# A change to a kernel

A Trainium2 kernel in Tile. Each change is traced through the code before it is run; then its result is given, and at the end why.

## The inputs

From the reference program:

~~~python
D_MODEL = 1024
BATCH = 1
SEQ = 512
DEPTH = 2
DEC_BATCH = 8
DEC_SEQ = 1
PAST_LEN = 1024
PAGE_SIZE = 128
N_A = DEPTH // 2
N_B = DEPTH - N_A
MEM_TOKENS = 256
MEM_HEADS = 4
MEM_W = D_MODEL // 4
MEM_HD = MEM_W // MEM_HEADS
MIX_MAIN = D_MODEL - MEM_W
RET_HEADS = 6
RET_HD = MIX_MAIN // RET_HEADS
RET_CHUNK = 128
SWA_HEADS = 12
SWA_KV_HEADS = 4
SWA_HD = MIX_MAIN // SWA_HEADS
WINDOW = 128
D_FF = 4 * D_MODEL
EPS = 1e-6
kernel_name = 'yoco_retention_swa_sink_memory_decoder'
F32 = jnp.float32
_drawn_inputs = setup_inputs
def setup_inputs(seed: int = 0) -> dict:
    key = jax.random.key(seed)
    ks = jax.random.split(key, 24)
    nrm = lambda k, shape, s: s * jax.random.normal(k, shape, jnp.float32)
    gain = lambda k, shape: 1.0 + 0.02 * jax.random.normal(k, shape, jnp.float32)
    return {
        'x_prompt': nrm(ks[0], (BATCH, SEQ, D_MODEL), 1.0),
        'x_sample': nrm(ks[1], (DEC_BATCH, DEC_SEQ, D_MODEL), 1.0),
        'cache_mem_k': nrm(ks[2], (DEPTH, DEC_BATCH, MEM_TOKENS, MEM_HEADS, MEM_HD), 1.0),
        'cache_mem_v': nrm(ks[3], (DEPTH, DEC_BATCH, MEM_TOKENS, MEM_HEADS, MEM_HD), 1.0),
        'state_ret': nrm(ks[4], (N_A, DEC_BATCH, RET_HEADS, RET_HD, RET_HD), 0.3),
        'cache_swa_k': nrm(ks[5], (DEC_BATCH, WINDOW, SWA_KV_HEADS, SWA_HD), 1.0),
        'cache_swa_v': nrm(ks[6], (DEC_BATCH, WINDOW, SWA_KV_HEADS, SWA_HD), 1.0),
        'mem_prompt': nrm(ks[7], (BATCH, MEM_TOKENS, D_MODEL), 1.0),
        'norm_mix': gain(ks[8], (DEPTH, D_MODEL)),
        'w_in_a': nrm(ks[9], (N_A, D_MODEL, 4 * MIX_MAIN + MEM_W), D_MODEL ** -0.5),
        'w_out_a': nrm(ks[10], (N_A, MIX_MAIN + MEM_W, D_MODEL), (MIX_MAIN + MEM_W) ** -0.5),
        'w_in_b': nrm(ks[11], (N_B, D_MODEL, MIX_MAIN + MEM_W), D_MODEL ** -0.5),
        'w_out_b': nrm(ks[12], (N_B, MIX_MAIN + MEM_W, D_MODEL), (MIX_MAIN + MEM_W) ** -0.5),
        'attn_sinks': nrm(ks[13], (N_B, SWA_HEADS), 1.0),
        'norm_mem': gain(ks[14], (DEPTH, D_MODEL)),
        'w_mem_kv': nrm(ks[15], (DEPTH, D_MODEL, 2 * MEM_W), D_MODEL ** -0.5),
        'norm_kv': gain(ks[16], (D_MODEL,)),
        'w_kv': nrm(ks[17], (D_MODEL, 2 * SWA_KV_HEADS * SWA_HD), D_MODEL ** -0.5),
        'norm_mlp': gain(ks[18], (DEPTH, D_MODEL)),
        'w_up': nrm(ks[19], (DEPTH, D_MODEL, D_FF), D_MODEL ** -0.5),
        'w_down': nrm(ks[20], (DEPTH, D_FF, D_MODEL), D_FF ** -0.5),
        'norm_final': gain(ks[21], (D_MODEL,)),
    }
def setup_inputs(seed=0):
    import zlib
    import numpy as np
    out = dict(_drawn_inputs(seed))
    spreads = {}
    factors = {'attn_sinks': 2.854, 'norm_mem': 2.773, 'norm_kv': 7.772, 'norm_final': 7.513}
    for name, (base, spread) in spreads.items():
        noise = np.random.default_rng([zlib.crc32(name.encode()), seed]).standard_normal(out[name].shape)
        drawn = base * np.exp(spread * noise) if base else spread * noise
        out[name] = jnp.asarray(drawn.astype(out[name].dtype))
    for name, factor in factors.items():
        out[name] = (out[name] * factor).astype(out[name].dtype)
    return out
~~~

## The kernel

This version passes the check below. Parts that the changes do not touch are left out, as marked.

~~~python
import math
from contextlib import ExitStack, contextmanager
import numpy as np
import concourse.bacc as bacc
import concourse.bass as bass
import concourse.tile as tile
from concourse import mybir
from concourse.bass_utils import run_bass_kernel_spmd
F32 = mybir.dt.float32
F32R = mybir.dt.float32r
I32 = mybir.dt.int32
AF = mybir.ActivationFunctionType
ALU = mybir.AluOpType
AX = mybir.AxisListType
P = 128
D = 1024
KT = D // P
T = 512
NB = 8
TT = T + NB
HALF = TT // 2
MEM = 256
RH = 6
NCH = T // P
SH = 12
FFG = 8
FK = 4
EPS = 1e-6
NEG = -1e30
DK = P ** -0.5
SCALE = 64 ** -0.5
RS = -8192.0
def alibi_slopes(n):
    def pow2(m):
        start = 2.0 ** (-8.0 / m)
        return [start ** (i + 1) for i in range(m)]
    if math.log2(n).is_integer():
        s = pow2(n)
    else:
        c = 2 ** int(math.floor(math.log2(n)))
        s = pow2(c) + pow2(2 * c)[0::2][: n - c]
    return np.asarray(s, np.float32)
SLOPES = alibi_slopes(SH)
LOG_G = np.log1p(-(2.0 ** (-5.0 - np.arange(RH)))).astype(np.float32)
G1 = [float(x) for x in np.exp(LOG_G)]
GC = [float(x) for x in np.exp(np.float32(P) * LOG_G)]
def head_of(blk, half):
    return 6 * (blk // 3) + 3 * half + blk % 3
GAINS = ("mix0", "mix1", "mem0", "mem1", "kv", "mlp0", "mlp1", "final")
def constants():
    idx = np.arange(P, dtype=np.float32)
    diff = idx[None, :] - idx[:, None]
    dec = np.where(diff >= 0, np.exp(np.maximum(diff, 0)[None] * LOG_G[:, None, None]), 0.0)
    wq = np.exp((idx + 1.0)[None, :] * LOG_G[:, None])
    dist = idx[:, None] + P - np.arange(2 * P, dtype=np.float32)[None, :]
    sb = np.zeros((P, P + 1), np.float32)
    msk = np.zeros((P, 2, P), np.float32)
    for j in range(4):
        for h in range(SH):
            sb[32 * j + h] = -SLOPES[h] * (P - np.arange(P + 1, dtype=np.float32))
    for b in range(NB):
        msk[b, b // 4, 32 * (b % 4):32 * (b % 4) + 32] = 1.0
    groups = {
        "c": {"ident": np.eye(P), "ones": np.ones((P, 1))},
        "ca": {"decay": (dec * DK).transpose(1, 0, 2), "wq": np.broadcast_to(wq[None], (P, RH, P)),
               "wk": np.exp((P - 1.0 - idx)[:, None] * LOG_G[None, :]) * DK},
        "cb": {"nd": np.where((dist >= 0) & (dist <= P), -dist, NEG), "sbias": sb, "msk": msk},
    }
    return {g: {n: np.ascontiguousarray(a, np.float32).reshape(P, -1) for n, a in c.items()} for g, c in groups.items()}
CONSTS = constants()
def build(tc, d, o):
    nc = tc.nc
    with ExitStack() as ctx:
        pool = lambda name, bufs, **kw: ctx.enter_context(tc.tile_pool(name=name, bufs=bufs, **kw))
# ... lines 75 to 78 left out
        sp = pool("sp", 2)
        banks = dict(mm=3, ws=2, wt=2, ot=1)
        pp = pool("pp", 1, space=bass.MemoryType.PSUM)
        now = {}
        @contextmanager
        def phase(name, **tags):
            with tc.tile_pool(name=name, bufs=1) as w:
                now["w"], now["tags"] = w, tags
                yield
        def ps(name, role):
            return pp.tile([P, 512], F32, name=name, tag=role, bufs=banks[role])
        def half(name, dt=F32, shape=None):
            return hp.tile(shape or [P, 4, TT], dt, name=name, tag="half")
        def blk(name, shape=None, tag="blk"):
            return now["w"].tile(shape or [P, TT], F32, name=name, tag=tag, bufs=now["tags"][tag])
        def ld(name, shape):
            return blk(name, shape, "ld")
        def small(name, shape, tag=None):
            return sp.tile(shape, F32, name=name, tag=tag or name)
        f = lambda ap: ap.bitcast(F32)
        v2 = lambda ap: ap.rearrange("p (a b) -> p a b", a=2)
        class Pair:
            def __init__(self, name):
                self.name, self.t = name, {}
            def _at(self, part, kt):
                k = part, kt // 4
                if k not in self.t:
                    self.t[k] = half(f"{self.name}{part}{kt // 4}", F32R)
                return self.t[k][:, kt % 4, :]
            def hi(self, kt, sl=slice(0, TT), rows=slice(0, P)):
                return self._at("h", kt)[rows, sl]
            def lo(self, kt, sl=slice(0, TT), rows=slice(0, P)):
                return self._at("l", kt)[rows, sl]
            def put(self, kt, src, sl=slice(0, TT), rows=slice(0, P)):
                nc.scalar.copy(out=self.hi(kt, sl, rows), in_=src)
                nc.vector.tensor_sub(out=self.lo(kt, sl, rows), in0=src, in1=f(self.hi(kt, sl, rows)))
        gains = cp.tile([P, len(GAINS), KT], F32, name="gains")
        sinks = cp.tile([P, SH + 1], F32, name="sinks")
        qdm = cp.tile([P, 2, NB, 32], F32, name="qdm")
        x = [cp.tile([P, TT], F32, name=f"x{i}") for i in range(KT)]
        nc.sync.dma_start(out=gains, in_=d["gains"])
        idle = cp.tile([P, 512], mybir.dt.bfloat16, name="idle")
        nc.vector.memset(idle, 0.0)
        t = ps("idle", "ot")
        for _ in range(10):
# ... lines 124 to 127 left out
        def const(group, get):
            n = sum(a.shape[1] for a in CONSTS[group].values())
            t = get([P, n], F32, name=group)
            nc.sync.dma_start(out=t, in_=d[group])
            out, i = [], 0
            for a in CONSTS[group].values():
                out.append(t[:, i:i + a.shape[1]])
                i += a.shape[1]
            return out
        ident, ones = const("c", cp.tile)
        def gain(name, kt):
            return gains[:, GAINS.index(name), kt:kt + 1]
        def chunk(src, n, name, get=wp.tile):
            raw = wp.tile([P, n], F32, name=f"{name}r", tag="wr")
            wh = get([P, n], F32R, name=f"{name}h", tag="wh")
            wl = get([P, n], F32R, name=f"{name}l", tag="wl")
            def fill(s=slice(0, n)):
                nc.sync.dma_start(out=raw[:, s], in_=src[:, s])
                nc.scalar.copy(out=wh[:, s], in_=raw[:, s])
                nc.vector.tensor_sub(out=wl[:, s], in0=raw[:, s], in1=f(wh[:, s]))
            return (wh, wl), fill
        def weights(*args, **kw):
            w, fill = chunk(*args, **kw)
            fill()
            return w
        halves = [slice(i * HALF, i * HALF + HALF) for i in range(2)]
        def product(t, w, act, b, s, order, nb, k):
            wh, wl = w
            for kt in order:
                ws = slice((kt * nb + b) * P, (kt * nb + b + 1) * P)
                for m, (w, a) in enumerate(((wh, act.hi), (wh, act.lo), (wl, act.hi))):
                    nc.tensor.matmul(t, w[:, ws], a(kt, halves[s]), start=kt == k[0] and m == 0, stop=kt == k[-1] and m == 2)
        def project(src, act, name, order=range(KT), nb=1):
            w = weights(src, len(order) * nb * P, name)
            for b in range(nb):
                for s, ts in enumerate(halves):
                    t = ps(f"{name}{b}{s}", "mm")[:, :HALF]
                    product(t, w, act, b, s, order, nb, order)
                    yield b, ts, t
        def split(a, kt, g):
            nc.scalar.mul(out=a.hi(kt), in_=x[kt], mul=gain(g, kt))
            nc.vector.scalar_tensor_tensor(
                out=a.lo(kt), in0=x[kt], scalar=gain(g, kt), in1=f(a.hi(kt)), op0=ALU.mult, op1=ALU.subtract)
        def split_gain(name, g):
            a = Pair(name)
            for kt in range(KT):
                split(a, kt, g)
            return a
        def rsqrt(out, v):
            n = list(v.shape)
            j, u, t = (small(f"rq{i}", n) for i in "jut")
            nc.vector.tensor_scalar(out=j.bitcast(I32), in0=v.bitcast(I32), scalar1=1, scalar2=None,
                                    op0=ALU.arith_shift_right)
            nc.vector.tensor_scalar(out=u.bitcast(I32), in0=j.bitcast(I32), scalar1=-1.0, scalar2=float(0x5F3759DF),
                                    op0=ALU.mult, op1=ALU.add)
            c = 1.0
            for i in range(3):
# ... lines 185 to 190 left out
        class Rms:
            def __init__(self, n, cw, name, tag):
                self.n, self.cw, self.name, self.tag = n, cw, name, tag
                self.acc = blk(f"{name}acc", [P, n], tag)
            def add(self, kt, src, eng=None):
                sq = self.acc if kt == 0 else blk(f"{self.name}sq{kt}", [P, self.n], self.tag)
                nc.scalar.square(out=sq, in_=src)
                if kt:
                    (eng or (nc.vector if kt == KT - 1 else nc.gpsimd)).tensor_add(out=self.acc, in0=self.acc, in1=sq)
            def finish(self):
                n, cw, name = self.n, self.cw, self.name
                nch = n // cw
                t = ps(f"{name}ms", "ot")
                for i in range(nch):
                    nc.tensor.matmul(t[:cw, i:i + 1], self.acc[:, i * cw:i * cw + cw], ones[:, 0:1], start=True, stop=True)
                v, y = small(f"rv{nch}", [cw, nch]), small(f"ry{nch}", [cw, nch])
                nc.vector.tensor_scalar(out=v, in0=t[:cw, 0:nch], scalar1=1.0 / D, scalar2=EPS, op0=ALU.mult, op1=ALU.add)
                rsqrt(y, v)
                r = rp.tile([P, n], F32, name=f"{name}r", tag="rms")
                per = 512 // cw
                for i in range(0, nch, per):
                    k = min(per, nch - i)
                    t = ps(f"{name}mt{i}", "wt")
                    for m in range(k):
                        nc.tensor.transpose(t[:, m * cw:m * cw + cw], y[:, i + m:i + m + 1].to_broadcast([cw, P]),
                                            ident[:cw, :cw])
                    nc.scalar.copy(out=r[:, i * cw:(i + k) * cw], in_=t[:, :k * cw])
                return y, r
        def rms(name, tag="blk"):
            m = Rms(TT, TT // 5, name, tag)
            for kt in range(KT):
                m.add(kt, x[kt])
            return m
        def evac(out, ts, t, r, scale=1.0):
            nc.vector.scalar_tensor_tensor(out=out[:, ts], in0=t, scalar=scale / RS, in1=r[:, ts], op0=ALU.mult, op1=ALU.mult)
        def normed(m, jobs):
            r = m.finish()[1]
            for out, scale in jobs:
                nc.vector.scalar_tensor_tensor(out=out, in0=out, scalar=scale / RS, in1=r, op0=ALU.mult, op1=ALU.mult)
            return r
        def first(m, jobs):
            for src, act, name, out in jobs:
                for _, ts, t in project(src, act, name):
                    nc.scalar.copy(out=out[:, ts], in_=t)
            return normed(m, [(j[-1], 1.0) for j in jobs])
        def residual(mb, ts, t):
            nc.vector.tensor_add(out=x[mb][:, ts], in0=t, in1=x[mb][:, ts])
        memkv, memx, ca, cb = {}, {}, {}, {}
        def mem_load():
            t = half("memx", shape=[P, KT, MEM])
            nc.sync.dma_start(out=t, in_=d["memT"])
            memx["x"] = [t[:, kt, :] for kt in range(KT)]
        def mem_rms():
            m = Rms(MEM, P, "mem", "qkv")
            for kt in range(KT):
                m.add(kt, memx["x"][kt])
            rt, r = m.finish()
            memx["rt"] = cp.tile([P, 2], F32, name="mem_rt")
            memx["r"] = cp.tile([P, MEM], F32, name="mem_r")
            nc.vector.tensor_scalar(out=memx["rt"], in0=rt, scalar1=1.0 / RS, scalar2=None, op0=ALU.mult)
            nc.vector.tensor_scalar(out=memx["r"], in0=r, scalar1=1.0 / RS, scalar2=None, op0=ALU.mult)
        def mem_kv(l):
            mh = half(f"mh{l}", F32R, [P, KT, MEM])
            ml = half(f"ml{l}", F32R, [P, KT, MEM])
            for kt in range(KT):
                if kt == KT // 2:
                    yield
                g, m = gain(f"mem{l}", kt), memx["x"][kt]
                nc.scalar.mul(out=mh[:, kt, :], in_=m, mul=g)
                nc.vector.scalar_tensor_tensor(
                    out=ml[:, kt, :], in0=m, scalar=g, in1=f(mh[:, kt, :]), op0=ALU.mult, op1=ALU.subtract)
            kT = cp.tile([P, 2, MEM], F32, name=f"memk{l}")
            v = cp.tile([P, 2, MEM], F32, name=f"memv{l}")
            for mb in range(2):
                wh, wl = weights(d["w_mem_kv"][l, mb], KT * P, f"wmk{l}{mb}")
                t = ps(f"memk{l}{mb}", "mm")[:, :MEM]
                for kt in range(KT):
                    ws = slice(kt * P, kt * P + P)
                    for m, (w, a) in enumerate(((wh, mh), (wh, ml), (wl, mh))):
                        nc.tensor.matmul(t, w[:, ws], a[:, kt, :], start=kt == 0 and m == 0, stop=kt == KT - 1 and m == 2)
                nc.vector.tensor_mul(out=kT[:, mb, :], in0=t, in1=memx["r"])
                yield
            for i in range(2):
                wh, wl = weights(d["w_mem_kv"][l, 2 + i], KT * P, f"wmv{l}{i}")
                t = ps(f"memv{l}{i}", "mm")[:, :2 * P].rearrange("p (s e) -> p s e", s=2)
                for s in range(2):
                    ms = slice(s * P, s * P + P)
                    for kt in range(KT):
                        ws = slice(kt * P, kt * P + P)
                        for m, (a, w) in enumerate(((mh, wh), (ml, wh), (mh, wl))):
                            nc.tensor.matmul(t[:, s, :], a[:, kt, ms], w[:, ws],
                                             start=kt == 0 and m == 0, stop=kt == KT - 1 and m == 2)
                for s in range(2):
                    nc.scalar.mul(out=v[:, s, i * P:i * P + P], in_=t[:, s, :], mul=memx["rt"][:, s:s + 1])
                yield
            nc.gpsimd.dma_start(out=o["mem_k"][l], in_=kT)
            nc.gpsimd.dma_start(out=o["mem_v"][l], in_=v)
            memkv[l] = (kT, v)
        def mem_attention(l, qm, out):
            kT, v = memkv[l]
            for bl in range(2):
                for hh in range(2):
                    r = slice(64 * hh, 64 * hh + 64)
                    p = [blk(f"p{l}{bl}{hh}{qp}", [P, 2, MEM], "wp") for qp in range(2)]
                    for qp in range(2):
                        s = ps(f"ms{l}{bl}{hh}{qp}", "ws").rearrange("p (b m) -> p b m", b=2)
                        for b in range(2):
                            q0 = (2 * qp + b) * P
                            nc.tensor.matmul(s[:, b, :], qm[bl][r, q0:q0 + P], kT[r, bl, :], start=True, stop=True)
                        nm, sm, ri = (small(n, [P, 2]) for n in ("nm", "sm", "ri"))
                        nc.vector.tensor_reduce(out=nm, in_=s, axis=AX.X, op=ALU.max, negate=True)
                        for b in range(2):
                            nc.scalar.activation(out=p[qp][:, b, :], in_=s[:, b, :], func=AF.Exp,
                                                 bias=nm[:, b:b + 1], accum_out=sm[:, b:b + 1])
                        nc.vector.reciprocal(out=ri, in_=sm)
                        for b in range(2):
                            pb = p[qp][:, b, :]
                            nc.vector.tensor_scalar(out=pb, in0=pb, scalar1=ri[:, b:b + 1], scalar2=None, op0=ALU.mult)
                    pv = ps(f"mo{l}{bl}{hh}", "ot")
                    for mh in range(2):
                        t = ps(f"mt{l}{bl}{hh}{mh}", "wt")
                        for qb in range(NCH):
                            nc.tensor.transpose(t[:, qb * P:qb * P + P], p[qb // 2][:, qb % 2, mh * P:mh * P + P], ident)
                        pT = blk(f"mpT{l}{bl}{hh}{mh}", [P, T], "wpT")
                        (nc.scalar.copy if mh else nc.vector.tensor_copy)(out=pT, in_=t)
                        nc.tensor.matmul(pv[r, :], v[:, mh, (2 * bl + hh) * 64:(2 * bl + hh) * 64 + 64], pT,
                                         start=mh == 0, stop=mh == 1)
                    out.put(6 + bl, pv[r, :], slice(0, T), r)
                    yield
        def mem_sample(l, qm, out):
            for bl in range(2):
                for hh in range(2):
                    r = slice(64 * hh, 64 * hh + 64)
                    nc.vector.tensor_copy(out=qdm[r, bl, :, 2 * bl + hh], in_=qm[bl][r, T:TT])
            for g in range(2):
                s = ps(f"ss{l}{g}", "ws")[:, 0:MEM]
                for j in range(4):
                    kc = ld(f"kc{l}{g}{j}", [P, 2, MEM])
                    nc.sync.dma_start(out=kc, in_=d["mem_k"][l, :, 4 * g + j])
                    for bl in range(2):
                        nc.tensor.matmul(s[32 * j:32 * j + 32, :], qdm[:, bl, 4 * g + j, :], kc[:, bl, :],
                                         start=bl == 0, stop=bl == 1, tile_position=(0, 32 * j))
                p = blk(f"sp{l}{g}", [P, MEM], "wp")
                nm, sm, ri = (small(n, [P, 1]) for n in ("snm", "ssm", "sri"))
                nc.vector.tensor_reduce(out=nm, in_=s, axis=AX.X, op=ALU.max, negate=True)
                nc.scalar.activation(out=p, in_=s, func=AF.Exp, bias=nm, accum_out=sm)
                nc.vector.reciprocal(out=ri, in_=sm)
                nc.vector.tensor_scalar(out=p, in0=p, scalar1=ri, scalar2=None, op0=ALU.mult)
                t = ps(f"st{l}{g}", "wt")[:, 0:MEM]
                for mh in range(2):
                    nc.tensor.transpose(t[:, mh * P:mh * P + P], p[:, mh * P:mh * P + P], ident)
                pT = blk(f"spT{l}{g}", [P, 2, P], "wpT")
                nc.vector.tensor_copy(out=pT.rearrange("p a b -> p (a b)"), in_=t)
                ov = ps(f"sv{l}{g}", "ot")[:, 0:MEM]
                for j in range(4):
                    vc = ld(f"vc{l}{g}{j}", [P, 2, MEM])
                    nc.sync.dma_start(out=vc, in_=d["mem_v"][l, :, 4 * g + j])
                    for mh in range(2):
                        nc.tensor.matmul(ov[32 * j:32 * j + 32, :], pT[:, mh, 32 * j:32 * j + 32], vc[:, mh, :],
                                         start=mh == 0, stop=mh == 1, tile_position=(0, 32 * j))
                osb = blk(f"so{l}{g}", [P, MEM], "wp")
                nc.scalar.copy(out=osb, in_=ov)
                tv = ps(f"sx{l}{g}", "wt")[:, 0:MEM].rearrange("p (l j c) -> p l j c", l=2, j=4)
                for bl in range(2):
                    nc.tensor.transpose(tv[:, bl], osb[:, bl * P:bl * P + P], ident)
                res = small("mres", [P, 2, 4])
                for bl in range(2):
                    for hh in range(2):
                        r = slice(64 * hh, 64 * hh + 64)
                        nc.vector.tensor_copy(out=res[r, bl, :], in_=tv[r, bl, :, 2 * bl + hh])
                for bl in range(2):
                    out.put(6 + bl, res[:, bl, :], slice(T + 4 * g, T + 4 * g + 4))
                yield
        def retention(h, q, k, v, out):
# ... lines 365 to 367 left out
                t = ps(f"rt{h}{i}", "wt")
# ... lines 369 to 378 left out
            t = ps(f"rs{h}", "ws")
# ... lines 380 to 385 left out
            t = ps(f"rk{h}", "ws")
            for n in range(NCH):
                nc.tensor.matmul(t[:, n * P:n * P + P], ktok[:, n, :], vtok[:, n, :], start=True, stop=True)
            S = blk(f"S{h}", [P, NCH, P], "wpT")
# ... lines 390 to 398 left out
                t = ps(f"rb{h}{g}", "wt").rearrange("p (b e) -> p b e", e=P)
# ... lines 400 to 409 left out
            NG = NCH + 2
# ... lines 411 to 433 left out
            tx, ty = ps(f"rx{h}", "wt"), ps(f"ry{h}", "wt")
# ... lines 435 to 437 left out
            nc.vector.tensor_copy(out=out[:, T:TT].rearrange("p (g j) -> p g j", g=2),
                                  in_=ty[:, 0:2 * P].rearrange("p (g j c) -> p g j c", g=2, j=4)[:, :, :, 0])
        def win_pair(kb, q, kT, vt, out, role):
            for qb in range(NCH):
                qs = slice(qb * P, qb * P + P)
                k0 = 0 if qb else P
                nk = 2 * P - k0
                ks = slice((qb - 1) * P + k0, qb * P + P)
                ot = ps(f"wo{kb}{qb}", "ot")
                for hh in range(2):
                    r = slice(64 * hh, 64 * hh + 64)
                    g = 2 * kb + hh
                    s = [ps(f"ws{g}{qb}{i}", role if i else "ws").rearrange("p (b m) -> p b m", b=2) for i in range(2)]
                    sv = [s[i // 2][:, i % 2, k0:] for i in range(3)]
                    for i in range(3):
                        nc.tensor.matmul(sv[i], q[3 * kb + i][r, qs], kT[r, ks], start=True, stop=True)
                    p = blk(f"wp{g}{qb}", [P, 3, 2 * P], "wp")
                    pv = p[:, :, k0:]
                    hq = 6 * kb + 3 * hh
                    for i in range(3):
                        nc.vector.scalar_tensor_tensor(out=pv[:, i, :], in0=cb["nd"][:, k0:], scalar=float(SLOPES[hq + i]),
                                                       in1=sv[i], op0=ALU.mult, op1=ALU.add)
                    m, nm, sm, es = (small(f"w{i}", [P, 3]) for i in ("m", "nm", "sm", "es"))
                    sk = sinks[:, hq:hq + 3]
                    nc.vector.tensor_reduce(out=m, in_=pv, axis=AX.X, op=ALU.max)
                    nc.vector.tensor_max(out=m, in0=m, in1=sk)
                    nc.vector.tensor_scalar(out=nm, in0=m, scalar1=-1.0, scalar2=None, op0=ALU.mult)
                    nc.vector.tensor_sub(out=es, in0=sk, in1=m)
                    nc.scalar.activation(out=es, in_=es, func=AF.Exp)
                    for i in range(3):
                        nc.scalar.activation(out=pv[:, i, :], in_=pv[:, i, :], func=AF.Exp, bias=nm[:, i:i + 1],
                                             accum_out=sm[:, i:i + 1])
                    nc.vector.tensor_add(out=sm, in0=sm, in1=es)
                    nc.vector.reciprocal(out=sm, in_=sm)
                    for i in range(3):
                        nc.gpsimd.tensor_scalar(out=pv[:, i, :], in0=pv[:, i, :], scalar1=sm[:, i:i + 1], scalar2=None,
                                                op0=ALU.mult)
                    kbs = range(k0 // P, 2)
                    for kk in kbs:
                        t = ps(f"wt{g}{qb}{kk}", "wt")
                        for i in range(3):
                            nc.tensor.transpose(t[:, i * P:i * P + P], p[:, i, kk * P:kk * P + P], ident)
                        pT = blk(f"wpT{g}{qb}{kk}", [P, 3 * P], "wpT")
                        nc.scalar.copy(out=pT, in_=t[:, 0:3 * P])
                        nc.tensor.matmul(ot[r, 0:3 * P], vt[:, qb - 1 + kk, g * 64:g * 64 + 64],
                                         pT, start=kk == k0 // P, stop=kk == 1)
                for i in range(3):
                    out.put(3 * kb + i, ot[:, i * P:i * P + P], qs)
                yield
        def win_sample(q, kT, vs, out):
            for i in range(6):
                for hh in range(2):
# ... lines 490 to 497 left out
            for g in range(2):
                s = ps(f"wss{g}", "ws")[:, 0:P + 1]
# ... lines 500 to 522 left out
                t = ps(f"wst{g}", "wt")
# ... lines 524 to 539 left out
                osb = blk(f"wsosb{g}", [P, MEM], "wp")
                nc.scalar.copy(out=osb, in_=ov)
                tv = ps(f"wsx{g}", "wt")[:, 0:MEM].rearrange("p (l j c) -> p l j c", l=2, j=4)
                for kb in range(2):
                    nc.tensor.transpose(tv[:, kb], osb[:, kb * P:kb * P + P], ident)
                res = small("wres", [P, 6, 4])
                for i in range(6):
                    for hh in range(2):
                        r = slice(64 * hh, 64 * hh + 64)
                        nc.vector.tensor_copy(out=res[r, i, :], in_=tv[r, i // 3, :, head_of(i, hh)])
                for i in range(6):
                    out.put(i, res[:, i, :], slice(T + 4 * g, T + 4 * g + 4))
                yield
        def mlp(l, last):
            a = split_gain(f"f{l}", f"mlp{l}")
            m = rms(f"f{l}")
            r = {}
            side = iter(()) if last else mem_kv(1)
            def up(g):
                hid = Pair(f"hid{l}{g}")
                us = [blk(f"u{l}{g}{mb}s", tag="u") for mb in range(FK)]
                src = lambda mb: (d["w_up"][l, g * FK + mb], a, f"u{l}{g}{mb}")
                if not r:
                    r[0] = first(m, [(*src(mb), us[mb]) for mb in range(2)])
                for mb, u in enumerate(us):
                    if g or mb > 1:
                        for _, ts, t in project(*src(mb)):
                            evac(u, ts, t, r[0])
                    nc.vector.scalar_tensor_tensor(out=u, in0=u, scalar=0.0, in1=u, op0=ALU.max, op1=ALU.mult)
                    hid.put(mb, u)
                if g:
                    next(side, None)
                return hid
            def down(g, hid):
                for n in range(KT // 2):
                    for b, ts, t in project(d["w_down"][l, g, n], hid, f"d{l}{g}{n}", range(FK), 2):
                        residual(2 * n + b, ts, t)
            def down_last(g, hid):
                ws = [weights(d["w_down"][l, g, n], FK * 2 * P, f"d{l}{g}{n}", get=wp.tile if n < 3 else now["w"].tile)
                      for n in range(KT // 2)]
                norm = iter(())
                for s, ts in enumerate(halves):
                    m = Rms(HALF, HALF // 4, f"y{s}", f"y{s}")
                    for mb in range(KT):
                        t = ps(f"d{l}{g}{mb}{s}", "mm")[:, :HALF]
                        product(t, ws[mb // 2], hid, mb % 2, s, range(FK), 2, range(FK))
                        residual(mb, ts, t)
                        m.add(mb, x[mb][:, ts])
                        next(norm, None)
                    steps(norm, 99)
                    norm = final(m, s, ts)
                steps(norm, 99)
            prev = up(0)
            for g in range(1, FFG):
                cur = up(g)
                down(g - 1, prev)
                prev = cur
            (down_last if last else down)(FFG - 1, prev)
        def steps(work, n=1):
            for _ in range(n):
                next(work, None)
        def layer_a():
            orq = [half(f"orq{i}") for i in range(2)]
            oret = [orq[h // 4][:, h % 4, :] for h in range(RH)]
            qm = [orq[1][:, 2 + i, :] for i in range(2)]
            out = Pair("oa")
            def beside():
                yield from mem_kv(0)
                yield from mem_sample(0, qm, out)
                yield from mem_attention(0, qm, out)
            side = beside()
            a = Pair("a")
            nc.gpsimd.memset(qdm, 0.0)
            chunks = [chunk(d["w_in_a"][i], D, f"qm{i}") for i in range(2)]
            acc = {(i, s): ps(f"qm{i}{s}", "ws" if i and s else "mm")[:, :HALF] for i in range(2) for s in range(2)}
            for kt in range(KT):
                if kt % 2 == 0:
                    for _, fill in chunks:
                        fill(slice(kt * P, kt * P + 2 * P))
                nc.sync.dma_start(out=x[kt], in_=d["xT"][:, kt, :])
                split(a, kt, "mix0")
                for (i, s), t in acc.items():
                    product(t, chunks[i][0], a, 0, s, [kt], 1, range(KT))
            m = Rms(TT, TT // 5, "a", "qkv")
            for kt in range(KT):
                m.add(kt, x[kt], nc.vector)
            for (i, s), t in acc.items():
                nc.scalar.copy(out=qm[i][:, halves[s]], in_=t)
            r = normed(m, [(q, SCALE) for q in qm])
            decay, wq, ca["wk"] = const("ca", now["w"].tile)
            ca["decay"] = decay.rearrange("p (h q) -> p h q", h=RH)
            ca["wq"] = wq.rearrange("p (h q) -> p h q", h=RH)
            nc.sync.dma_start(out=sinks, in_=d["sinks"])
            for h in range(RH):
                qkv = [blk(f"{s}{h}", tag="qkv") for s in "qkv"]
                for i in range(3):
                    for _, ts, t in project(d["w_in_a"][2 + 3 * h + i], a, f"qkv{h}{i}"):
                        evac(qkv[i], ts, t, r)
                    if h:
                        steps(side)
                retention(h, *qkv, oret[h])
                if h == 0:
                    mem_load()
                    mem_rms()
            steps(side, 99)
            for h in range(RH):
                gt = blk(f"gt{h}")
                for _, ts, t in project(d["w_in_a"][20 + h], a, f"ga{h}"):
                    evac(gt, ts, t, r, 0.5)
                th = blk(f"th{h}")
                nc.scalar.activation(out=th, in_=gt, func=AF.Tanh)
                nc.vector.scalar_tensor_tensor(out=gt, in0=th, scalar=1.0, in1=gt, op0=ALU.add, op1=ALU.mult)
                nc.vector.tensor_mul(out=gt, in0=gt, in1=oret[h])
                out.put(h, gt)
            for mb in range(KT):
                for _, ts, t in project(d["w_out_a"][mb], out, f"oa{mb}", [6, 7, 0, 1, 2, 3, 4, 5]):
                    residual(mb, ts, t)
        def layer_b():
            kvx = split_gain("kv", "kv")
            b = split_gain("b", "mix1")
            m = rms("b", "wp")
            r = None
            sb = now["w"].tile
            cb["qdw"] = sb([P, 2, NB, 32], F32, name="qdw")
            nc.gpsimd.memset(cb["qdw"], 0.0)
            cb["nd"], cb["sbias"], msk = const("cb", sb)
            cb["msk"] = msk.rearrange("p (g q) -> p g q", g=2)
            qb_ = [half(f"qb{i}") for i in range(2)]
            q = [qb_[i // 4][:, i % 4, :] for i in range(8)]
            qm = q[6:8]
            kvb = half("kvb", shape=[P, 4 * TT])
            kT = [kvb[:, i * TT:(i + 1) * TT] for i in range(2)]
            vt = kvb[:, 2 * TT:2 * TT + NCH * MEM].rearrange("p (n e) -> p n e", n=NCH)
            vT = [blk(f"vT{i}") for i in range(2)]
            src = lambda i: (d["w_kv"][i], kvx, f"kv{i}")
            r = first(m, [(*src(i), kT[i]) for i in range(2)])
            for i in range(2):
                for _, ts, t in project(*src(2 + i)):
                    evac(vT[i], ts, t, r)
            nc.gpsimd.dma_start(out=o["swa_kp"], in_=kvb[:, 0:2 * TT].rearrange("p (i t) -> p i t", i=2)[:, :, T - P:T])
            for n in range(2):
                t = ps(f"vtokp{n}", "wt")
                for m in range(2):
                    for i in range(2):
                        nc.tensor.transpose(t[:, m * MEM + i * P:m * MEM + i * P + P],
                                            vT[i][:, (2 * n + m) * P:(2 * n + m + 1) * P], ident)
                nc.scalar.copy(out=vt[:, 2 * n:2 * n + 2, :].rearrange("p b e -> p (b e)"), in_=t)
            nc.gpsimd.dma_start(out=o["swa_vp"], in_=vt[:, NCH - 1, :])
            vs = small("vs", [P, 2, NB])
            for i in range(2):
                nc.vector.tensor_copy(out=vs[:, i, :], in_=vT[i][:, T:TT])
            out = Pair("ob")
            def project_q(blocks):
                for i in blocks:
                    for _, ts, t in project(d["w_in_b"][i], b, f"qb{i}"):
                        evac(q[i], ts, t, r, SCALE)
            project_q(range(3))
            w0 = win_pair(0, q, kT[0], vt, out, "ws")
            w1 = win_pair(1, q, kT[1], vt, out, "mm")
            ms, ws, ma = mem_sample(1, qm, out), win_sample(q, kT, vs, out), mem_attention(1, qm, out)
            steps(w0, 2)
            project_q(range(6, 8))
            steps(w0, 2)
            project_q(range(3, 6))
            for w in (ms, w1, ma, ws, w1, ma, ms, w1, ma, ws, w1, ma):
                steps(w)
            for mb in range(KT):
                for _, ts, t in project(d["w_out_b"][mb], out, f"ob{mb}"):
                    residual(mb, ts, t)
        def final(m, s, ts):
            r = m.finish()[1]
            y = now["w"].tile([P, KT, HALF], F32, name=f"y{s}", tag="y", bufs=1)
            for kt in range(KT):
                nc.vector.scalar_tensor_tensor(out=y[:, kt], in0=x[kt][:, ts], scalar=gains[:, len(GAINS) - 1, kt:kt + 1], in1=r, op0=ALU.mult, op1=ALU.mult)
                if kt % 4 == 3:
                    nc.sync.dma_start(out=o["yT"][:, kt - 3:kt + 1, ts], in_=y[:, kt - 3:kt + 1])
                yield
        with phase("A", blk=2, qkv=6, wp=2, wpT=2, qw=1, kvs=1, ld=5):
            layer_a()
        with phase("FA", blk=4, u=4):
# ... lines 720 to 724 left out
OUTS = {
    "yT": (P, KT, TT), "ret_p": (P, RH, P), "ret_s": (P, RH, NB, P), "swa_kp": (P, 2, P), "swa_vp": (P, MEM),
    "swa_ks": (P, 2, NB, P), "swa_vs": (P, NB, MEM), "mem_k": (2, P, 2, MEM), "mem_v": (2, P, 2, MEM),
}
def _fm(a):
    return a.T.reshape(-1, P, a.shape[0]).transpose(1, 0, 2)
def _tiles(w, n=P):
    k, m = w.shape
    return w.reshape(k // P, P, m // n, n).transpose(2, 1, 0, 3).reshape(m // n, P, -1)
def kernel(**inputs):
    i = {k: np.asarray(v) for k, v in inputs.items()}
    heads = [head_of(b, s) for b in range(6) for s in range(2)]
    cols = np.concatenate([np.arange(64 * h, 64 * h + 64) for h in heads] + [np.arange(768, 1024)])
    blocks_a = [24, 25] + [j * 6 + h for h in range(RH) for j in range(3)] + list(range(18, 24))
    g = {"mix0": i["norm_mix"][0], "mix1": i["norm_mix"][1], "mem0": i["norm_mem"][0], "mem1": i["norm_mem"][1],
         "kv": i["norm_kv"], "mlp0": i["norm_mlp"][0], "mlp1": i["norm_mlp"][1], "final": i["norm_final"]}
    sinks = np.zeros((P, SH + 1), np.float32)
    sinks[:, :SH] = i["attn_sinks"][0][None]
    for j in range(4):
        sinks[32 * j:32 * j + SH, SH] = i["attn_sinks"][0]
    arrays = {
        **{n: np.concatenate(list(c.values()), axis=1) for n, c in CONSTS.items()},
        "gains": np.stack([g[n].reshape(KT, P) for n in GAINS]).transpose(2, 0, 1),
        "sinks": sinks,
        "xT": np.concatenate([_fm(i["x_prompt"][0]), _fm(i["x_sample"][:, 0])], axis=2),
        "memT": _fm(i["mem_prompt"][0]),
        "w_in_a": _tiles(i["w_in_a"][0])[blocks_a],
        "w_out_a": _tiles(i["w_out_a"][0]),
        "w_in_b": _tiles(i["w_in_b"][0][:, cols]),
        "w_out_b": _tiles(i["w_out_b"][0][cols]),
        "w_kv": _tiles(i["w_kv"]),
        "w_mem_kv": np.stack([_tiles(w) for w in i["w_mem_kv"]]),
        "w_up": np.stack([_tiles(w) for w in i["w_up"]]),
        "w_down": np.stack([np.stack([_tiles(h, 2 * P) for h in np.split(w, FFG)]) for w in i["w_down"]]),
        "mem_k": i["cache_mem_k"].reshape(2, NB, MEM, 2, P).transpose(0, 4, 1, 3, 2),
        "mem_v": i["cache_mem_v"].reshape(2, NB, 2, P, MEM).transpose(0, 3, 1, 2, 4),
        "S0": i["state_ret"][0].transpose(2, 1, 0, 3),
        "swa_k": i["cache_swa_k"].reshape(NB, P, 2, P).transpose(3, 2, 0, 1),
        "swa_v": i["cache_swa_v"].reshape(NB, P, MEM).transpose(1, 0, 2),
    }
    nc = bacc.Bacc("TRN2", target_bir_lowering=False, num_devices=1)
    feed, d, o = {}, {}, {}
    for n, a in arrays.items():
        feed[f"in_{n}"] = np.ascontiguousarray(a)
        d[n] = nc.dram_tensor(f"in_{n}", a.shape, F32, kind="ExternalInput").ap()
    for n, s in OUTS.items():
        o[n] = nc.dram_tensor(f"out_{n}", s, F32, kind="ExternalOutput").ap()
# ... lines 772 to 774 left out
    z = {n: np.asarray(res[f"out_{n}"]) for n in OUTS}
    y = z["yT"].transpose(2, 1, 0).reshape(TT, D)
    return (
        np.ascontiguousarray(y[:T]).reshape(1, T, D),
        np.ascontiguousarray(y[T:]).reshape(NB, 1, D),
        np.ascontiguousarray(z["ret_p"].transpose(1, 0, 2))[None, None],
        np.ascontiguousarray(z["ret_s"].transpose(2, 1, 0, 3))[None],
        np.ascontiguousarray(z["swa_kp"].transpose(2, 1, 0)).reshape(1, P, 4, 64),
        np.ascontiguousarray(z["swa_vp"]).reshape(1, P, 4, 64),
        np.ascontiguousarray(z["swa_ks"].transpose(2, 3, 1, 0)).reshape(NB, P, 4, 64),
        np.ascontiguousarray(z["swa_vs"].transpose(1, 0, 2)).reshape(NB, P, 4, 64),
        np.ascontiguousarray(z["mem_k"].transpose(0, 3, 2, 1)).reshape(2, 1, MEM, 4, 64),
        np.ascontiguousarray(z["mem_v"].transpose(0, 2, 1, 3)).reshape(2, 1, MEM, 4, 64),
    )
~~~

## The check

Each version is built for the chip and then run in the instruction-level simulator with its race detector on. The run must end, and the outputs must be finite and agree with the reference within bounds. A version can fail by a data race, a semaphore race, a deadlock, NaN or inf, wrong values, a read of memory that it has not written, or a refusal by the build. The simulator fills memory that was never written with NaN and refuses most reads of bytes that still belong to an earlier tile. Tile gives a tile its slot at its first write; tiles of one tag take their slots in the order in which the code first writes them, while other ready work may be reordered; a deadlock over slots is found when the kernel is built.

## Change 1, to the kernel above

~~~diff
--- before.py
+++ after.py
@@ -30,6 +30,7 @@
 DK = P ** -0.5
 SCALE = 64 ** -0.5
 RS = -8192.0
+ORDER_B = "ksakakaskqqqwqwqwqwSSWWWW"
 def alibi_slopes(n):
     def pow2(m):
         start = 2.0 ** (-8.0 / m)
@@ -228,11 +229,11 @@
             for out, scale in jobs:
                 nc.vector.scalar_tensor_tensor(out=out, in0=out, scalar=scale / RS, in1=r, op0=ALU.mult, op1=ALU.mult)
             return r
-        def first(m, jobs):
+        def first(m, jobs, scale=1.0):
             for src, act, name, out in jobs:
                 for _, ts, t in project(src, act, name):
                     nc.scalar.copy(out=out[:, ts], in_=t)
-            return normed(m, [(j[-1], 1.0) for j in jobs])
+            return normed(m, [(j[-1], scale) for j in jobs])
         def residual(mb, ts, t):
             nc.vector.tensor_add(out=x[mb][:, ts], in0=t, in1=x[mb][:, ts])
         memkv, memx, ca, cb = {}, {}, {}, {}
@@ -622,7 +623,7 @@
                     product(t, chunks[i][0], a, 0, s, [kt], 1, range(KT))
             m = Rms(TT, TT // 5, "a", "qkv")
             for kt in range(KT):
-                m.add(kt, x[kt], nc.vector)
+                m.add(kt, x[kt])
             for (i, s), t in acc.items():
                 nc.scalar.copy(out=qm[i][:, halves[s]], in_=t)
             r = normed(m, [(q, SCALE) for q in qm])
@@ -671,38 +672,36 @@
             kT = [kvb[:, i * TT:(i + 1) * TT] for i in range(2)]
             vt = kvb[:, 2 * TT:2 * TT + NCH * MEM].rearrange("p (n e) -> p n e", n=NCH)
             vT = [blk(f"vT{i}") for i in range(2)]
-            src = lambda i: (d["w_kv"][i], kvx, f"kv{i}")
-            r = first(m, [(*src(i), kT[i]) for i in range(2)])
-            for i in range(2):
-                for _, ts, t in project(*src(2 + i)):
-                    evac(vT[i], ts, t, r)
-            nc.gpsimd.dma_start(out=o["swa_kp"], in_=kvb[:, 0:2 * TT].rearrange("p (i t) -> p i t", i=2)[:, :, T - P:T])
-            for n in range(2):
-                t = ps(f"vtokp{n}", "wt")
-                for m in range(2):
+            vs = small("vs", [P, 2, NB])
+            out = Pair("ob")
+            def project_kv(i):
+                for _, ts, t in project(d["w_kv"][i], kvx, f"kv{i}"):
+                    evac((kT + vT)[i], ts, t, r)
+                if i == 1:
+                    nc.gpsimd.dma_start(out=o["swa_kp"],
+                                        in_=kvb[:, 0:2 * TT].rearrange("p (i t) -> p i t", i=2)[:, :, T - P:T])
+                if i == 3:
+                    for n in range(2):
+                        t = ps(f"vtokp{n}", "wt")
+                        for m in range(2):
+                            for i in range(2):
+                                nc.tensor.transpose(t[:, m * MEM + i * P:m * MEM + i * P + P],
+                                                    vT[i][:, (2 * n + m) * P:(2 * n + m + 1) * P], ident)
+                        nc.scalar.copy(out=vt[:, 2 * n:2 * n + 2, :].rearrange("p b e -> p (b e)"), in_=t)
+                    nc.gpsimd.dma_start(out=o["swa_vp"], in_=vt[:, NCH - 1, :])
                     for i in range(2):
-                        nc.tensor.transpose(t[:, m * MEM + i * P:m * MEM + i * P + P],
-                                            vT[i][:, (2 * n + m) * P:(2 * n + m + 1) * P], ident)
-                nc.scalar.copy(out=vt[:, 2 * n:2 * n + 2, :].rearrange("p b e -> p (b e)"), in_=t)
-            nc.gpsimd.dma_start(out=o["swa_vp"], in_=vt[:, NCH - 1, :])
-            vs = small("vs", [P, 2, NB])
-            for i in range(2):
-                nc.vector.tensor_copy(out=vs[:, i, :], in_=vT[i][:, T:TT])
-            out = Pair("ob")
-            def project_q(blocks):
-                for i in blocks:
-                    for _, ts, t in project(d["w_in_b"][i], b, f"qb{i}"):
-                        evac(q[i], ts, t, r, SCALE)
-            project_q(range(3))
-            w0 = win_pair(0, q, kT[0], vt, out, "ws")
-            w1 = win_pair(1, q, kT[1], vt, out, "mm")
-            ms, ws, ma = mem_sample(1, qm, out), win_sample(q, kT, vs, out), mem_attention(1, qm, out)
-            steps(w0, 2)
-            project_q(range(6, 8))
-            steps(w0, 2)
-            project_q(range(3, 6))
-            for w in (ms, w1, ma, ws, w1, ma, ms, w1, ma, ws, w1, ma):
-                steps(w)
+                        nc.vector.tensor_copy(out=vs[:, i, :], in_=vT[i][:, T:TT])
+            def project_q(i):
+                for _, ts, t in project(d["w_in_b"][i], b, f"qb{i}"):
+                    evac(q[i], ts, t, r, SCALE)
+            r = first(m, [(d["w_in_b"][6 + i], b, f"qb{6 + i}", qm[i]) for i in range(2)], SCALE)
+            work = {
+                "k": (project_kv(i) for i in range(4)), "q": (project_q(i) for i in range(6)),
+                "w": win_pair(0, q, kT[0], vt, out, "ws"), "W": win_pair(1, q, kT[1], vt, out, "ws"),
+                "s": mem_sample(1, qm, out), "S": win_sample(q, kT, vs, out), "a": mem_attention(1, qm, out),
+            }
+            for w in ORDER_B:
+                steps(work[w])
             for mb in range(KT):
                 for _, ts, t in project(d["w_out_b"][mb], out, f"ob{mb}"):
                     residual(mb, ts, t)
~~~

### Trace

1. Hunks in order.
 - A constant `ORDER_B` of letters is added.
 - `first` gains `scale`, passed to `normed`.
 - Layer A's `m.add(kt, x[kt])` drops `nc.vector`, so six of its adds move to GpSimd (tag `qkv`).
 - In layer B the norm's `first` now runs on w_in_b blocks 6 and 7 into `qm`. The KV work moves into `project_kv(i)` and the q work into `project_q(i)`. `win_pair` 1 takes role `"ws"` instead of `"mm"`. A dict of generators is driven by `for w in ORDER_B: steps(work[w])`. This touches tag `half` (qb0, qb1, kvb, ob tiles) and PSUM tags mm, ws, wt and ot.

2. `first(..., scale)`. Each job copies raw products with `nc.scalar.copy(out=out[:, ts], in_=t)`, then `normed` multiplies in place by `scale / RS` and r. For `qm` the scale is SCALE, the factor that `evac(q[i], ts, t, r, SCALE)` applied to blocks 6 and 7 before. The default of 1.0 leaves `mlp` alone. The job tuple ends with `qm[i]`, so `j[-1]` is the right output. Closed.

3. Layer A's adds. With `eng` None the choice is `nc.vector if kt == KT - 1 else nc.gpsimd`. For kt = 0 there is no add; kt = 1..6 go to GpSimd and kt = 7 to VectorE. The operands `self.acc` and `sq` are SBUF tiles of tag `qkv`; the Trainium skill's PSUM page bars GpSimd from PSUM only, and no operand lies there. Each add reads the `acc` that the one before wrote, a dependency Tile tracks by tile access. Legal and ordered.

4. Do the names in the new closures bind? `project_kv` reads `r`, assigned by `r = first(m, ...)` before the loop calls any worker. Its inner `for m` and `for i` are locals of `project_kv`; the test `if i == 3` precedes the reuse of `i`, and `i == 1` is tested earlier still. `(kT + vT)[i]` joins two lists of two: i = 0, 1 give kT and 2, 3 give vT, matching the old `src(2 + i)`. The `vs` copies follow the evac of vT. The names hold.

5. Are readers placed after writers? The string begins `k s a k a k a s k`. `mem_sample` and `mem_attention` need `qm`, which `first` writes, and `mem_attention` also needs `memkv[1]`, filled in the MLP phase. The KV work need not be finished for them. The fourth k stands before any w, so kT, vt and `vs` exist when windows start. Three q precede the first w, and `win_pair(0)` uses q[0..2]. The other three q sit between the w steps, and W, which uses q[3..5], follows them all. Order is sound.

6. PSUM roles. In `win_pair`, `s` takes two tiles: for kb = 0 both had role ws, and ws has 2 buffers. With `"ws"` for kb = 1 the same two buffers serve both tiles. They are read by the three `scalar_tensor_tensor` lines before the next trip, so they are freed without waiting for anything later. The banks total 3 + 2 + 2 + 1 = 8, unchanged. No cycle here.

7. `half` slots. First writes in layer B now run: kvx (4), b (4), qb1, kvb, then ob's h1 and l1 by the first s. That is 12 before the last k frees kvx; previously ob was first written after all kvx reads. Does this lock? The buffer count of `hp` is not printed. If l1 had to wait, the remaining k projections need mm tiles, weight tiles and kvb or vT, none of which depends on l1; they are ready work that may overtake, and they release kvx. No cycle follows from the printed lines, though the count stays unknown.

8. Does each generator get as many steps as it yields? Count the 25 letters: `k s a k a k a s k q q q w q w q w q w S S W W W W`.
 - k: positions 1, 4, 6, 9, so 4, matching range(4).
 - q: positions 10, 11, 12, 14, 16, 18, so 6, matching range(6).
 - w: positions 13, 15, 17, 19, so 4, matching NCH = 4 yields. W: 4, likewise.
 - s: positions 2 and 8, so 2, matching the two g trips. S: 2, against the `for g in range(2)` with a printed `yield`.
 - a: positions 3, 5, 7, so 3.
 `mem_attention` yields once for each (bl, hh), so four times. The replaced tuple held `ma` four times.

9. Run `a` by hand. `steps(work["a"])` calls `next` once.
 - First call: (0,0), ending in `out.put(6, pv[0:64], slice(0, T), rows 0..63)`.
 - Second: (0,1), block 6, rows 64..127.
 - Third: (1,0), block 7, rows 0..63.
 The trip (1,1), which would put block 7, rows 64..127, columns 0..511, is never asked for. After the loop there is no drain such as `steps(side, 99)`; layer B goes straight to the output projection.

10. Does anything else write those bytes? `out` is `Pair("ob")`; block 7 lives in tiles h1 and l1 at index 3. `mem_sample` puts blocks 6 and 7 only at `slice(T + 4 * g, T + 4 * g + 4)`, columns 512..519. `win_pair` puts 3*kb + i, blocks 0..5. The printed puts of `win_sample` are blocks 0..5 as well, and its left-out lines precede the `out.put(i, ...)` that is shown. No memset covers the Pair. So rows 64..127, columns 0..511 of block 7 stay unwritten under this tile, in both hi and lo.

11. Who reads them? `project(d["w_out_b"][mb], out, f"ob{mb}")` uses `order=range(KT)`. For kt = 7 the moving operand is `act.hi(7, halves[s])`, with `rows=slice(0, P)`: all 128 partitions, columns 0..259 for s = 0 and 260..519 for s = 1. `wh` with `act.lo` reads the lo tile the same way. Hence the first mb, s = 0, kt = 7 reads 64 partitions by 260 columns never written in this tile. The slot is either fresh, filled with NaN, or carries bytes of an earlier half tile, which the simulator refuses to let be read. Tile's tracking cannot repair this, since no writer exists.

12. Weighing. Steps 2 to 6 close; step 7 leaves only an unprinted buffer count with no cycle shown. Steps 8 to 11 give a fault certain on every schedule: `ORDER_B` has three a's where `mem_attention` needs four, and the output projection reads the missing quarter. A NaN in the output would be a consequence of that same read. The forecast is a read of unwritten or stale tile bytes at the `ob` projection.

Verdict before the run: it reads memory that it has not written, or goes out of bounds (chance of passing: 2 in 100).

### Result

The version read memory that it had not written, or went out of bounds.

~~~text
RuntimeError: Attempt to read data for sbuf tensor obh1_8174 (id: 721) accessed memory that's potentially conflicting with
  - hid07h0_7144 (line 92, 
~~~

## Trying a fix

Steps 8 to 11 found this: the message, cut after "(line 92,", refuses a read of `obh1`, the hi tile of step 10, over bytes of `hid07h0`, hence step 11's stale slot. A repair must supply the fourth `a` before the output projection.

~~~diff
--- before.py
+++ after.py
@@ -31,5 +31,5 @@
 SCALE = 64 ** -0.5
 RS = -8192.0
-ORDER_B = "ksakakaskqqqwqwqwqwSSWWWW"
+ORDER_B = "ksakakaskaqqqwqwqwqwSSWWWW"
 def alibi_slopes(n):
     def pow2(m):
~~~

The fourth `a` runs trip (1,1), whose put writes block 7, rows 64..127, columns 0..511, in hi and lo. With the sample columns, block 7 is then whole. The trip takes no new `half` slot and follows the last k, so `kvx` needs nothing from it. It adds one more use of the single `ot` bank and of `wp` and `wpT`, whose counts in layer B are not printed, but three like trips were already built. A second fault hidden behind this read is the remaining risk, and a small one. Chance of passing: 93 in 100.

The patched version passed the check.

The passing run confirms that the missing fourth step was the whole of what this check caught, and that one more trip fits the slots; the patched version was not run on a chip. It cures the fault, since the missing quarter is now computed and written, and gives up no part of the change. `for w in ORDER_B:` still drains nothing, so a later edit of the string could drop a step again; that loop is the other place to mend.

## Why change 1 failed

The rule is the one stated under "The check": the simulator refuses most reads of bytes that still belong to an earlier tile, here the projection's read of block 7. Before the change, the explicit tuple stepped `ma` once for each of its four yields, so block 7 was whole before the projection. A chip would be harmed too (not run): by the code the projection would multiply leftover bytes, in the hi tile those of the MLP's `hid07h0` by the message, in place of one head's output.

The trace in hindsight. Steps 8 and 9 decided it, and steps 10 and 11 followed the missing quarter to the `ob` projection; these hold. The failing run settles step 11's alternative between a fresh slot and an earlier tile's bytes in favour of the latter. It also closes step 7's doubt, since the program was built and reached the simulator, so it had no slot deadlock, though the `half` count remains unprinted. Step 10 leaned in part on left-out lines of `win_sample`; both runs are consistent with its reading. The patched version differs by one letter and passed.

To carry over. When hand-ordered generator steps replace an explicit schedule, count each letter against the yields of its generator, and check whether anything drains the rest before the shared output tile is read whole.
